# A change to a kernel

A Trainium2 kernel in raw Bass. Each change is traced through the code before it is run; then its result is given, and at the end why.

## The inputs

From the reference program:

~~~python
D_MODEL = 1024
BATCH = 1
SEQ = 512
DEPTH = 2
DEC_BATCH = 8
DEC_SEQ = 8
PAST_LEN = 1024
PAGE_SIZE = 128
HEAD_DIM = 64
MIX_WIDTH = D_MODEL
H_A = (MIX_WIDTH // 2) // HEAD_DIM
D_A = H_A * HEAD_DIM
D_B = MIX_WIDTH - D_A
G_B = 8
DG_B = D_B // G_B
H_C = (MIX_WIDTH // 2) // HEAD_DIM
D_C = H_C * HEAD_DIM
D_D = MIX_WIDTH - D_C
CHUNK = 128
QBLOCK = 128
CONV_W = 3
D_FF = 4 * D_MODEL
N_EVEN = (DEPTH + 1) // 2
N_ODD = DEPTH // 2
EPS = 1e-6
FORGET_BIAS = 2.0
EVEN_WIDTHS = (D_A, D_A, D_A, H_A, D_B, D_B)
ODD_WIDTHS = (D_C, D_C, D_C, D_D, D_D, D_D)
kernel_name = "fox_sgu_stickbreak_shortconv_decoder_step"
~~~

The reference program's inputs, by name, type and shape:

~~~text
x_prompt: float32 [1, 512, 1024]
x_sample: float32 [8, 8, 1024]
cache_fox_k: float32 [1, 80, 128, 8, 64]
cache_fox_v: float32 [1, 80, 128, 8, 64]
cache_fox_logf: float32 [1, 80, 128, 8]
cache_sb_k: float32 [1, 80, 128, 8, 64]
cache_sb_v: float32 [1, 80, 128, 8, 64]
state_conv: float32 [1, 8, 2, 512]
page_table: int32 [8, 8]
g_mix: float32 [2, 1024]
g_mlp: float32 [2, 1024]
g_final: float32 [1024]
w_up: float32 [2, 1024, 4096]
w_down: float32 [2, 4096, 1024]
w_in_even: float32 [1, 1024, 2568]
b_forget: float32 [1, 8]
sgu_g: float32 [1, 512]
sgu_b: float32 [1, 512]
w_spatial: float32 [1, 8, 128, 128]
b_spatial: float32 [1, 8, 128]
w_out_even: float32 [1, 1024, 1024]
w_in_odd: float32 [1, 1024, 3072]
conv_w: float32 [1, 3, 512]
w_out_odd: float32 [1, 1024, 1024]
~~~

## The kernel

This version passes the check below. Parts that the changes do not touch are left out, as marked.

~~~python
import concourse.bass as bass
from concourse import mybir
from contextlib import ExitStack
def trunk(nc, x_prompt, x_sample, cache_fox_k, cache_fox_v, cache_fox_logf, cache_sb_k, cache_sb_v, state_conv,
          page_table, g_mix, g_mlp, g_final, w_up, w_down, w_in_even, b_forget, sgu_g, sgu_b, w_spatial,
          b_spatial, w_out_even, w_in_odd, conv_w, w_out_odd,
          y_prompt, y_sample, p_fox_k, p_fox_v, p_fox_logf, p_sb_k, p_sb_v, p_conv,
          s_fox_k, s_fox_v, s_fox_logf, s_sb_k, s_sb_v, s_conv, s_sgu_v):
    F32, F32R, I32, BF16 = mybir.dt.float32, mybir.dt.float32r, mybir.dt.int32, mybir.dt.bfloat16
    ALU, ACT, AX = mybir.AluOpType, mybir.ActivationFunctionType, mybir.AxisListType
    ds = bass.ds
    P = 128
    NP = x_prompt.shape[1]
    NB, NT = x_sample.shape[0], x_sample.shape[1]
# ... lines 15 to 21 left out
    DA = NH * HD
    CT = DA // P
    POOL = cache_fox_k.shape[1]
    PG = page_table.shape[1]
# ... lines 26 to 33 left out
    NK, NV, NKT = 8, 12, 4
# ... lines 35 to 41 left out
    with ctx:
# ... lines 43 to 67 left out
        after = place("after", [P, P], F32)
# ... lines 69 to 77 left out
        ones_w = ones[:, 0:1].broadcast_to([P, PG * P + NS])
# ... lines 79 to 81 left out
        pages = place("pages", [1, NB * PG], I32)
# ... lines 83 to 87 left out
        D_past = place("D_past", [P, PG, NB, NH], F32)
# ... lines 89 to 109 left out
        lf_raw = place("lf_raw", [NB * PG, P, NH], F32, vr_addr)
        lf_pos = place("lf_pos", [P, NH, NB, PG], F32, vr_addr + 4096)
        lf_suf = place("lf_suf", [P, NH, NB, PG], F32, vr_addr + 6144)
# ... lines 113 to 137 left out
        SP_ = place("SP_", [P, PG * P + NS], F32)
        PTS = place("PTS", [P, PG + 1, P], F32)
        OSB = place("OSB", [P, 2, P], F32)
        KTS = place("KTS", [P, NKT, DA], F32)
        KRX = place("KRX", [P, NK - 2, DA], F32)
        VRX = place("VRX", [P, NV - 8, DA], F32)
        x_addr = at[0]
        NF = place("NF", [P, 2, 2, NP], F32)
        D_T = place("D_T", [NB * NH, PG, P], F32, v_feat_addr + 2 * NP * 4)
        NBI = place("NBI", [P, NB // 2, NS], F32, v_feat_addr + 2 * NP * 4 + PG * P * 4)
        KP = place("KP", [P, 2, 2, NP], F32, x_addr)
        SK = place("SK", [P, PG * P + NS], F32, v_feat_addr + 2 * NP * 4)
# ... lines 150 to 155 left out
        S = {}
# ... lines 157 to 170 left out
        for i in range(NK):
            sems(f"k_in{i}")
        for i in range(NV):
            sems(f"v_in{i}")
        sems("mask_rows", "mask_set", "stored_v", "rec", "srec", "ttr_sample")
        for L in range(2):
            sems(f"nat_turned{L}", f"nat_dve{L}", f"nat_act{L}", f"q_block{L}",
                 f"ring{L}", f"scores{L}", f"page_scored{L}", f"av{L}", f"v_used{L}", f"sample_av{L}",
# ... lines 179 to 196 left out
        dn_v = [w_down[l].rearrange("(g k p) n -> g p k n", p=P, k=KT) for l in range(2)]
        in_v = [w_in_even[0].rearrange("(k p) n -> p k n", p=P), w_in_odd[0].rearrange("(k p) n -> p k n", p=P)]
        out_v = [w_out_even[0].rearrange("(k p) n -> p k n", p=P), w_out_odd[0].rearrange("(k p) n -> p k n", p=P)]
        FCOL = 3 * DA
        cache_k = [cache_fox_k, cache_sb_k]
        cache_v = [cache_fox_v, cache_sb_v]
        MLP_ORDER = [("up", 0), ("up", 1), ("down", 0), ("up", 2), ("down", 1), ("up", 3), ("down", 2), ("down", 3)]
        G_IN, G_OUT, G_MLP = [G_IN0, G_IN1], [G_OUT0, G_OUT1], [G_MLP0, G_MLP1]
        n_b = [2 * CT, 3 * CT]
        G_QKV = [G_IN[L] + n_b[L] for L in range(2)]
        TASKS = [(c, i) for c in range(CT) for i in range(TT - 1, -1, -1)]
        NTASK, NPAGE, PAIRS, SLOTS = len(TASKS), NB * PG, NB // 2, 20
        PPP = 2 * PG
        WID = [(i + 1) * P for c, i in TASKS]
        def page_of(n):
            p, q = divmod(n, PPP)
            hf, q = divmod(q, PG)
            b2, j4 = divmod(q, 4)
            return p, hf, b2, j4
        def page_row(n):
            p, hf, b2, j4 = page_of(n)
            return (2 * p + b2) * PG + hf * 4 + j4
        def extras(L, s):
            p, q = divmod(s, 4)
            if q == 1 and p >= 1:
                return [("sp", p - 1, x) for x in range(3)]
            if q == 2 and p < PAIRS:
                return [("new", p, 0)]
            if q == 3 and p < PAIRS - 1 and L == 0:
                return [("nf", p + 1, 0), ("nf", p + 1, 1)]
            return []
        def ring_order(L):
            order = [("nf", 0, 0), ("nf", 0, 1), ("fn", 0, 0), ("dr", 0, 0), ("dr", 0, 1)] if L == 0 else []
            for s in range(SLOTS + 1):
                if s < NTASK:
                    order.append(("page", 4 * s, 0))
                if 2 <= s < NTASK + 2:
                    order += [("p", s - 2, 0), ("p", s - 2, 1)]
                if s < NTASK:
                    order.append(("page", 4 * s + 1, 0))
                order += extras(L, s)
                if s < NTASK:
                    order += [("page", 4 * s + 2, 0), ("page", 4 * s + 3, 0)]
                if s % 4 == 0 and s >= 8:
                    order.append(("out", s // 4 - 2, 0))
            return order
        def copies_on_act(L, ev):
            kind, a, b = ev
            if kind == "new":
                return L == 1
            return (a if kind == "page" else b) % 2 == (1 if kind == "p" else 0) and kind not in ("out", "fn")
        RING = [ring_order(L) for L in range(2)]
        RING_NO = [{ev: g for g, ev in enumerate(RING[L])} for L in range(2)]
        def ring_copied(L, g):
            on_act = copies_on_act(L, RING[L][g])
            return f"ring_{'act' if on_act else 'dve'}{L}", sum(copies_on_act(L, ev) == on_act for ev in RING[L][:g + 1])
        def ring_bank(L, g):
            return B[2 + g % 4]
# ... lines 255 to 260 stand in the diff
            return 16 * (sum(per) + n // ring + 1)
        LAST_RING = [2 + (len(RING[L]) - 1) % 4 for L in range(2)]
        OUT_BANKS = [[(B[0], B[1]), (B[4], B[5]) if LAST_RING[L] < 4 else (B[2], B[3])] for L in range(2)]
        NG = TT + 1
        N_LFQ = 20
        NAT = [[("g", i) for i in range(TT + 1)] + [("k", i) for i in range(TT + 1)] + [("v", i) for i in range(TT + 1)],
               [("k", i) for i in range(TT + 1)] + [("v", i) for i in range(TT + 1)]]
        def pa_tile(i):
            return PA[:, ds(i, 1), :].rearrange("p o t -> p (o t)")
        def pb_tile(i):
            return PB[:, ds(i, 1), :].rearrange("p o t -> p (o t)")
        def nat_counts(L, kind):
            n = max(n for n, (k, i) in enumerate(NAT[L]) if k == kind) + 1
            return (n + 1) // 2, n // 2
        def nat_src(kind, c, i):
            t = {"k": PA[:, CT + c, :], "v": PA[:, 2 * CT + c, :], "g": PB[:, CT + c, :]}[kind]
            return t[:, i * P:min((i + 1) * P, T)]
        def nat_bank(L, n):
            kind = NAT[L][n][0]
            return B[4 + n % 2] if kind == "g" else B[4 + n % 4] if kind == "k" else B[n % 4]
        def nat_dst(kind, i):
            t = {"k": KN, "v": VN, "g": GN}[kind]
            return t[:, i, :] if i < TT else t[0:NS, i, :]
        N_STORES = 3 + 2
        block = ctx.enter_context(nc.Block())
        @block.sync
        def _(sp):
            for h in range(2):
                cols = slice(h * DM // 2, (h + 1) * DM // 2)
                sp.dma_start(XN[:, 0:TT, cols], x_prompt[0].rearrange("(i p) d -> p i d", p=P)[:, :, cols]).then_inc(S["x_in"], 16)
                sp.dma_start(XN[0:NS, TT, cols], x_sample.rearrange("b t d -> (b t) d")[:, cols]).then_inc(S["x_in"], 16)
                if h == 0:
                    sp.dma_start(vec_rows[0:2 * KT, :], g_mix.rearrange("l (k p) -> (l k) p", p=P)).then_inc(S["vec_in"], 16)
                    sp.dma_start(vec_rows[2 * KT:4 * KT, :], g_mlp.rearrange("l (k p) -> (l k) p", p=P)).then_inc(S["vec_in"], 16)
                    sp.dma_start(vec_rows[4 * KT:5 * KT, :], g_final.rearrange("(k p) -> k p", p=P)).then_inc(S["vec_in"], 16)
                    sp.dma_start(vec_rows[5 * KT:n_vec, :], conv_w[0].rearrange("w (k p) -> (w k) p", p=P)).then_inc(S["vec_in"], 16)
            sp.dma_start(pages[0:1, :], page_table.rearrange("(o a) b -> o (a b)", o=1)).then_inc(S["pt_in"], 16)
            sp.dma_start(bf[:, :], b_forget[0:1, :].partition_broadcast(P)).then_inc(S["small_in"], 16)
            def load_weights(view, col0):
                def body(g, i, u, more):
                    sp.wait_ge(S["w_low"], g + 1)
                    sp.dma_start(WR[u][:, :, :], view[:, :, ds(i * P + col0, P)]).then_inc(S[f"w_loaded{u}"], 16)
                return body
            for L in range(2):
                side = FCOL + (NH if L == 0 else 0)
                for u in range(2):
                    load_weights(in_v[L], side)(G_IN[L] + u, u, u, None)
                if L == 0:
                    sp.dma_start(WF[:, :, :], in_v[0][:, :, FCOL:FCOL + P]).then_inc(S["wf_in"], 16)
                unit_loop(sp, load_weights(in_v[L], side + 2 * P), G_IN[L] + 2, 2)
                if L == 0:
                    for q in range(NPAGE - N_LFQ, NPAGE):
                        v = sp.value_load(pages[0:1, q:q + 1], min_val=0, max_val=POOL - 1)
                        sp.dma_start(lf_raw[q:q + 1, :, :], cache_fox_logf[0][ds(v, 1)]).then_inc(S["lfq_in"], 16)
                unit_loop(sp, load_weights(in_v[L], side + 4 * P), G_IN[L] + 4, n_b[L] - 4)
                unit_loop(sp, load_weights(in_v[L], 0), G_QKV[L], 3 * CT)
                def load_k(n):
                    v = sp.value_load(pages[0:1, page_row(n):page_row(n) + 1], min_val=0, max_val=POOL - 1)
                    if n >= NK:
                        sp.wait_ge(S[f"ring{L}"], RING_NO[L][("page", n - NK, 0)] + 1)
                    elif n == 2:
                        sp.wait_ge(S["stored_kn"], 32 * (L + 1))
                        if L == 0:
                            sp.wait_ge(S["nat_turned0"], NG)
                        else:
                            sp.wait_ge(S["ue_set"], 1)
                    sp.dma_start(k_slot(n), cache_k[L][0][ds(v, 1)].rearrange("o p h d -> (o p) (h d)")
                                 ).then_inc(S[f"k_in{n % NK}"], 16)
                for u in range(2):
                    load_weights(out_v[L], 0)(G_OUT[L] + u, u, u, None)
                for n in range(NPAGE):
                    load_k(n)
                unit_loop(sp, load_weights(out_v[L], 2 * P), G_OUT[L] + 2, KT - 2)
                g = G_MLP[L]
                for kind, grp in MLP_ORDER:
                    view = up_v[L] if kind == "up" else dn_v[L][grp]
                    unit_loop(sp, load_weights(view, grp * DM if kind == "up" else 0), g, KT)
                    g += KT
            for i in (TT, 0, 1, 2, 3):
                if i == TT:
                    sp.wait_ge(S["y_scaled"], 1)
                    sp.dma_start(y_sample.rearrange("b t d -> (b t) d"), XN[0:NS, TT, :]).then_inc(S["y_stored"], 16)
                else:
                    sp.wait_ge(S["y_scaled"], i + 2)
                    sp.dma_start(y_prompt[0].rearrange("(i p) d -> p i d", p=P)[:, i, :], XN[:, i, :]).then_inc(S["y_stored"], 16)
            sp.wait_ge(S["y_stored"], (TT + 1) * 16)
            sp.wait_ge(S["stored"], N_STORES * 16)
            sp.wait_ge(S["stored_kn"], 4 * 16)
            sp.wait_ge(S["stored_v"], 4 * 16)
        @block.gpsimd
        def _(pool):
            g = nc.gpsimd
            g.memset(ident[:], 0.0).then_inc(S["zeroed"], 1)
            pool.wait_ge(S["zeroed"], 1)
            g.affine_select(out=ident[:], in_=ident[:], compare_op=ALU.not_equal, fill=1.0, base=0, pattern=[[-1, P]], channel_multiplier=1).then_inc(S["ident_set"], 1)
            for t in (zero_col, head_rep, step_rep, row_rep, row_neg, mask_f):
                g.memset(t[:], 0.0)
            for t in (ones, upto, after, seq_upto, seq_same):
                last = g.memset(t[:], 1.0)
            last.then_inc(S["zeroed"], 1)
            pool.wait_ge(S["zeroed"], 2)
            sel = g.affine_select
            def step(ins, n=[2]):
                n[0] += 1
                ins.then_inc(S["zeroed"], 1)
                pool.wait_ge(S["zeroed"], n[0])
            sel(out=upto[:], in_=upto[:], compare_op=ALU.is_ge, fill=0.0, base=0, pattern=[[1, P]], channel_multiplier=-1)
            step(sel(out=after[:], in_=after[:], compare_op=ALU.is_gt, fill=0.0, base=0, pattern=[[-1, P]], channel_multiplier=1))
            for h in range(2):
                r = slice(HD * h, HD * h + HD)
                for m, cmp, fill in ((0, ALU.not_equal, 1.0), (1, ALU.is_ge, NEG), (2, ALU.is_gt, NEG)):
                    step(sel(out=mask_f[r, m], in_=mask_f[r, m], compare_op=cmp, fill=fill, base=0, pattern=[[HD, 2], [-1, P]], channel_multiplier=1))
            for p in range(NB // 2):
                step(sel(out=head_rep[:, p], in_=head_rep[:, p], compare_op=ALU.not_equal, fill=1.0, base=-2 * NH * p, pattern=[[-1, NH], [-NH, 2], [0, NT]], channel_multiplier=1))
            step(sel(out=row_rep[:], in_=row_rep[:], compare_op=ALU.not_equal, fill=1.0, base=0, pattern=[[0, NH], [-1, 2 * NT]], channel_multiplier=1))
            for m, cmp in ((0, ALU.is_ge), (1, ALU.is_gt)):
                step(sel(out=row_neg[:, m], in_=row_neg[:, m], compare_op=cmp, fill=NEG, base=0, pattern=[[-NT, 2], [-1, NT]], channel_multiplier=1))
                step(sel(out=row_neg[:, m], in_=row_neg[:, m], compare_op=ALU.is_ge, fill=NEG, base=NT - 1, pattern=[[NT, 2], [0, NT]], channel_multiplier=-1))
            step(sel(out=step_rep[:], in_=step_rep[:], compare_op=ALU.not_equal, fill=1.0, base=0, pattern=[[0, NB], [-1, NT]], channel_multiplier=1))
            step(sel(out=seq_same[:], in_=seq_same[:], compare_op=ALU.is_ge, fill=0.0, base=0, pattern=[[-NT, NB]], channel_multiplier=1))
            sel(out=seq_same[:], in_=seq_same[:], compare_op=ALU.is_ge, fill=0.0, base=NT - 1, pattern=[[NT, NB]], channel_multiplier=-1)
            for t, cmp, rows, base, fill in ((seq_upto, ALU.is_ge, slice(0, NS), 0, 0.0), (seq_upto, ALU.is_ge, slice(NS, P), 0, 0.0)):
                step(sel(out=t[rows], in_=t[rows], compare_op=ALU.is_ge, fill=fill, base=base, pattern=[[-NT, NB], [0, NT]], channel_multiplier=1))
                step(sel(out=t[rows], in_=t[rows], compare_op=cmp, fill=fill, base=base, pattern=[[NT, NB], [1, NT]], channel_multiplier=-1))
            g.drain().then_inc(S["consts"], 1)
            pool.wait_ge(S["pt_in"], 16)
            for q in range(NB * PG - N_LFQ):
                v = pool.value_load(pages[0:1, q:q + 1], min_val=0, max_val=POOL - 1)
                pool.dma_start(lf_raw[q:q + 1, :, :], cache_fox_logf[0][ds(v, 1)]).then_inc(S["lfp_in"], 16)
            def load_v(L, n):
# ... lines 391 to 397 stand in the diff
                        pool.wait_ge(S["mixed"], CT)
                        pool.wait_ge(S["stored"], 16 * 3)
                    else:
                        pool.wait_ge(S["conv_out"], CT)
                    pool.wait_ge(S["stored_kn"], 32 * (L + 1))
                pool.dma_start(v_slot(n), cache_v[L][0][ds(v, 1)].rearrange("o p h d -> (o p) (h d)")
                               ).then_inc(S[f"v_in{n % NV}"], 16)
            for L in range(2):
                tk_p, tk_s = ((p_fox_k, s_fox_k), (p_sb_k, s_sb_k))[L]
                tv_p, tv_s = ((p_fox_v, s_fox_v), (p_sb_v, s_sb_v))[L]
                if L == 0:
                    pool.wait_ge(S["lf_suffixed"], 1)
                    pool.wait_ge(S["d_past"], 1)
                    pool.dma_start(WSN[:, :, :], w_spatial[0].rearrange("g t s -> t g s")).then_inc(S["sgu_in"], 16)
                    pool.dma_start(g_row[:, :], sgu_g[0:1, :].partition_broadcast(P)).then_inc(S["sgu_in"], 16)
                    pool.dma_start(b_row[:, :], sgu_b[0:1, :].partition_broadcast(P)).then_inc(S["sgu_in"], 16)
                    for g8 in range(GB):
                        pool.dma_start(bs_row[HD * (g8 % 2):HD * (g8 % 2) + HD, g8 // 2, :],
                                       b_spatial[0, g8:g8 + 1, :].partition_broadcast(HD)).then_inc(S["sgu_in"], 16)
                    pool.wait_ge(S["f_logf"], 1)
                    pool.dma_start(p_fox_logf[0, 0].rearrange("(i p) h -> p i h", p=P), LF[:, 3, 0:TT, :]).then_inc(S["stored"], 16)
                    pool.dma_start(s_fox_logf[0].rearrange("b t h -> (b t) h"), LF[NS:P, 3, TT, :]).then_inc(S["stored"], 16)
                    pool.wait_ge(S["ln_done"], 1)
                    pool.dma_start(s_sgu_v[0].rearrange("b t d -> (b t) d"), GN[0:NS, TT, :]).then_inc(S["stored"], 16)
                else:
                    pool.wait_ge(S["unit_done"], G_IN1 + 1)
                    pool.dma_start(prev_n[0:2 * NB, :], state_conv[0].rearrange("b r d -> (b r) d")).then_inc(S["state_in"], 16)
                    for n in range(8):
                        load_v(1, n)
                    pool.wait_ge(S["tail_copied"], 1)
                    pool.dma_start(p_conv[0, 0], tail_n[0:2, :]).then_inc(S["stored"], 16)
                    pool.dma_start(s_conv[0].rearrange("b r d -> (b r) d"), tail_n[2:2 + 2 * NB, :]).then_inc(S["stored"], 16)
                pool.wait_ge(S[f"nat_dve{L}"], nat_counts(L, "k")[0])
                pool.wait_ge(S[f"nat_act{L}"], nat_counts(L, "k")[1])
                pool.dma_start(tk_p[0, 0].rearrange("(i p) h d -> p i (h d)", p=P), KN[:, 0:TT, :]).then_inc(S["stored_kn"], 16)
                pool.dma_start(tk_s[0].rearrange("b t h d -> (b t) (h d)"), KN[0:NS, TT, :]).then_inc(S["stored_kn"], 16)
                if L == 0:
                    pool.wait_ge(S["sgu_out"], CT)
                    for n in range(8):
                        load_v(0, n)
                pool.wait_ge(S[f"nat_dve{L}"], nat_counts(L, "v")[0])
                pool.wait_ge(S[f"nat_act{L}"], nat_counts(L, "v")[1])
                pool.dma_start(tv_p[0, 0].rearrange("(i p) h d -> p i (h d)", p=P), VN[:, 0:TT, :]).then_inc(S["stored_v"], 16)
                pool.dma_start(tv_s[0].rearrange("b t h d -> (b t) (h d)"), VN[0:NS, TT, :]).then_inc(S["stored_v"], 16)
                for n in range(8, NPAGE):
                    load_v(L, n)
        @block.scalar
        def _(act):
            A = nc.scalar.activation
            nc.scalar.preload_act_table_set("natural_log_exp_and_others")
            def cut_high(g):
                act.wait_ge(S[f"w_loaded{g % 2}"], 16 * (g // 2 + 1))
                if g > 1:
                    act.wait_ge(S["unit_done"], g)
                A(WH[g % 2][:], WR[g % 2][:], ACT.Copy).then_inc(S["w_high"], 1)
            def next_high(g, u, more):
                if more == "second":
                    cut_high(g + 2)
                if more != "next":
                    return
                act.wait_ge(S[f"w_loaded{1 - u}"], loads_after(g, u))
                act.wait_ge(S["unit_done"], g + 1)
                A(WH[1 - u][:], WR[1 - u][:], ACT.Copy).then_inc(S["w_high"], 1)
            def loads_after(g, u):
                return (g - u) * 8 + (16 if u == 0 else 32)
            def evac_in(tile_of):
                def body(g, i, u, more):
                    next_high(g, u, more)
                return body
            def split_high(z, k):
                gain = vec[:, NORM_G[z] + k:NORM_G[z] + k + 1]
                if z < 4:
                    A(H_OF[z][0][:, k, :], X[:, k, :], ACT.Copy, scale=gain).then_inc(S["h_high"], 1)
                else:
                    A(Y[:, k, :], X[:, k, :], ACT.Copy, scale=gain).then_inc(S["y_gained"], 1)
            def evac_sq(z):
                def body(g, i, u, more):
                    next_high(g, u, more)
                    act.wait_ge(S["evac_dve"], g + 3)
                    split_high(z, i)
                    A(TMP[:, u, :], X[:, i, :], ACT.Square).then_inc(S["x_squared"], 1)
                    if z == 4 and i >= 1:
                        y_natural(i - 1)
                return body
            def y_natural(k):
                act.wait_ge(S["y_turned"], k + 1)
                A(XN[:, 0:TT, k * P:(k + 1) * P], B[4 + 2 * (k % 2)][:, :].rearrange("p (i c) -> p i c", c=P), ACT.Copy)
                A(XN[0:NS, TT, k * P:(k + 1) * P], B[5 + 2 * (k % 2)][0:NS, 0:P], ACT.Copy).then_inc(S["y_copied"], 1)
            def evac_none(g, i, u, more):
                next_high(g, u, more)
            def evac_up(L, grp):
                m0 = L * FG * KT + grp * KT
                def body(g, i, u, more):
                    next_high(g, u, more)
                    act.wait_ge(S["relu_scaled"], i + (m0 + 1))
                    A(TMP[:, u, :], TMP[:, u, :], ACT.Square).then_inc(S["relu_squared"], 1)
                    act.wait_ge(S["relu_squared"], i + (m0 + 1))
                    A(ffH[grp % 2][:, ds(i, 1), :], TMP[:, u, :], ACT.Copy).then_inc(S["ff_high"], 1)
                return body
            def norm(z):
                act.wait_ge(S["rms_mean"], z + 1)
                A(R[:], R[:], ACT.Ln).then_inc(S["rms_ln"], 1)
                act.wait_ge(S["rms_ln"], z + 1)
                A(R[:], R[:], ACT.Exp, scale=-0.5).then_inc(S["rms_scale"], 1)
            act.wait_ge(S["vec_turned"], 2)
            for k in range(KT):
# ... lines 504 to 512 left out
            for L in range(2):
# ... lines 514 to 562 left out
                def copy_ring(*ev):
                    if ev not in RING_NO[L] or not copies_on_act(L, ev):
                        return
                    kind, a, b = ev
                    g = RING_NO[L][ev]
                    bank = ring_bank(L, g)
                    act.wait_ge(S[f"ring{L}"], g + 1)
                    if kind == "new":
                        cols = slice(PG * P, PG * P + NS)
                        A(SP_[:, cols], bank[:, 0:NS], ACT.Sigmoid)
                        done = A(SK[:, cols], bank[:, 0:NS], ACT.Sigmoid, scale=-1.0)
                    elif kind == "page":
# ... lines 575 to 577 left out
                    elif kind == "p":
                        done = A(PT[:, b, 0:WID[a]], bank[:, 0:WID[a]], ACT.Copy)
                    elif kind == "nf":
# ... lines 581 to 583 left out
                    elif kind == "dr":
                        done = A(D_T[:, 4 * b:4 * b + 4, :].rearrange("p j k -> p (j k)"), bank[0:NB * NH, :], ACT.Copy)
                    elif b < 2:
                        done = A(PTS[:, 4 * b:4 * b + 4, :].rearrange("p j r -> p (j r)"), bank[:, :], ACT.Copy)
                    else:
                        done = A(PTS[0:NS, PG, :], bank[0:NS, 0:P], ACT.Copy)
# ... lines 590 to 610 left out
                def sample_half(p, hf):
                    act.wait_ge(S["page_scored1"], PPP * p + PG * (hf + 1))
# ... lines 613 to 620 left out
                def sample_out_high(p):
                    g = RING_NO[L][("out", p, 0)]
                    act.wait_ge(S[f"ring{L}"], g + 1)
# ... lines 624 to 631 left out
                for s in range(SLOTS + 1):
                    p, q = divmod(s, 4)
                    copy_ring("page", 4 * s, 0)
# ... lines 635 to 644 left out
                    copy_ring("page", 4 * s + 1, 0)
                    for ev in extras(L, s):
                        copy_ring(*ev)
                    copy_ring("page", 4 * s + 2, 0)
                    if 2 <= s < NTASK + 2:
                        out_high(s - 2)
                    copy_ring("page", 4 * s + 3, 0)
# ... lines 652 to 689 left out
        def _(dve):
# ... lines 691 to 719 left out
            def evac_add(z, banks=None):
                def body(g, i, u, more):
                    next_low(g, u, more)
                    dve.wait_ge(S["unit_done"], g + 2)
                    for h in range(2):
                        x = X[:, ds(i, 1), h * TH:(h + 1) * TH].rearrange("p o t -> p (o t)")
# ... lines 726 to 733 left out
            def evac_up(L, grp, b0=0, z=None):
                m0 = L * FG * KT + grp * KT
                def body(g, i, u, more):
# ... lines 737 to 745 left out
                    V.tensor_tensor(ffL[grp % 2][:, ds(i, 1), :], TMP[:, u, :].unsqueeze(1),
                                    ffH[grp % 2][:, ds(i, 1), :].bitcast(F32), ALU.subtract).then_inc(S["evac_dve"], 1)
# ... lines 748 to 768 left out
            for L in range(2):
# ... lines 770 to 784 left out
                if L == 0:
# ... lines 786 to 797 left out
                    V.memset(lf_suf[:, :, :, PG - 1:PG], 0.0).then_inc(S["lf_suffix_step"], 1)
                    for j in range(PG - 2, -1, -1):
                        dve.wait_ge(S["lf_suffix_step"], PG - 1 - j)
                        V.tensor_tensor(lf_suf[:, :, :, j], lf_suf[:, :, :, j + 1], lf_pos[:, :, :, j + 1], ALU.add).then_inc(S["lf_suffix_step"], 1)
                    dve.wait_ge(S["lf_suffix_step"], PG)
# ... lines 803 to 811 left out
                    V.tensor_copy(D_past[:].rearrange("p j b h -> p h b j"),
                                  B7[:, :].rearrange("p (h b j) -> p h b j", h=NH, j=PG)).then_inc(S["d_past"], 1)
# ... lines 814 to 947 left out
                def copy_ring(*ev):
                    if ev not in RING_NO[L] or copies_on_act(L, ev):
                        return
                    kind, a, b = ev
                    g = RING_NO[L][ev]
                    bank = ring_bank(L, g)
                    dve.wait_ge(S[f"ring{L}"], g + 1)
                    if kind == "page":
# ... lines 956 to 958 left out
                    elif kind == "p":
                        done = V.tensor_copy(PT[:, b, 0:WID[a]], bank[:, 0:WID[a]])
                    elif kind == "new":
                        name, count = ring_copied(0, RING_NO[0][("fn", 0, 0)])
                        dve.wait_ge(S[name], count)
                        dve.wait_ge(S["half_read0"], 2 * a + 1)
                        done = V.tensor_tensor_reduce(out=SP_[:, PG * P:PG * P + NS], in0=bank[:, 0:NS], in1=NBI[:, a, :], scale=-1.0, scalar=stat[:, 12:13],
                                                      op0=ALU.add, op1=ALU.min, accum_out=stat[:, 13:14])
                    elif kind == "nf":
                        done = V.tensor_copy(NF[:, a % 2, b, :], bank[:, :])
                    elif kind == "fn":
                        done = V.tensor_tensor(NBI[:], bank[:, 0:NS].unsqueeze(1).broadcast_to([P, PAIRS, NS]), late_neg[:, 0], ALU.add)
                    elif kind == "dr":
# ... lines 972 to 975 left out
                def prompt_shift(k):
                    n, (c, i) = WID[k], TASKS[k]
                    dve.wait_ge(S["scores0"], k + 1)
                    for e in range(2):
                        name, count = ring_copied(0, RING_NO[0][("nf", c, e)])
                        dve.wait_ge(S[name], count)
# ... lines 982 to 1010 left out
                def sample_shift(p, hf):
                    dve.wait_ge(S["page_scored0"], PPP * p + PG * (hf + 1))
                    if hf == 1:
                        name, count = ring_copied(0, RING_NO[0][("new", p, 0)])
                        dve.wait_ge(S[name], count)
# ... lines 1016 to 1023 left out
                n_past, n_all = PG * P, PG * P + NS
# ... lines 1025 to 1040 left out
                def sample_out_low(p):
                    g = RING_NO[L][("out", p, 0)]
# ... lines 1043 to 1054 left out
                for s in range(SLOTS + 1):
                    p, q = divmod(s, 4)
# ... lines 1057 to 1069 left out
                    elif 1 <= s <= NTASK:
                        scan_keep(s - 1, 0)
                    copy_ring("page", 4 * s + 1, 0)
# ... lines 1073 to 1084 left out
                    copy_ring("page", 4 * s + 3, 0)
# ... lines 1086 to 1125 left out
        def _(pe):
# ... lines 1127 to 1210 left out
            for L in range(2):
# ... lines 1212 to 1231 left out
                if L == 0:
                    M(B[6][:, 0:4 * NT], row_rep[:].rearrange("p h r -> p (h r)"), row_neg[:].rearrange("p m b t -> p (m b t)"),
                      start=True, stop=True).then_inc(S["mask_rows"], 1)
                    pe.wait_ge(S["lfp_in"], 16 * (NB * PG - N_LFQ))
                    pe.wait_ge(S["lfq_in"], 16 * N_LFQ)
                    for h in range(NH):
                        last = TR(B[7][:, h * NB * PG:(h + 1) * NB * PG], lf_raw[:, :, h], ident[0:NB * PG, 0:NB * PG])
# ... lines 1239 to 1263 left out
                            M(B[5][:, i * NH:(i + 1) * NH], (upto if ii == i else ones)[:], LF[:, 3, ii, :], start=(ii == 0), stop=(ii == i))
                    M(B[5][0:NS, 64:64 + NH], seq_upto[NS:P].rearrange("p b t -> p (b t)"), LF[NS:P, 3, TT, :],
                      start=True, stop=True).then_inc(S["F_sums"], 1)
                    pe.wait_ge(S["sgu_in"], 16 * (3 + GB))
                    pe.wait_ge(S["d_past"], 1)
                    for g in range(GB):
                        last = TR(B[6 + g // 4][:, (g % 4) * P:(g % 4 + 1) * P], WSN[:, g, :], ident[:])
                    last.then_inc(S["ws_turned"], 1)
                    unit_loop(pe, unit(HH, HL), G_QKV[0] + 6, 2)
                    pe.wait_ge(S["ws_masked"], 1)
                    M(B[4][0:NS, 0:GB * NT], step_rep[:].rearrange("p b t -> p (b t)"), WST[0:NT, :, 0:NT], start=True, stop=True).then_inc(S["rep_done"], 1)
                    unit_loop(pe, unit(HH, HL), G_QKV[0] + 8, 2)
                    pe.wait_ge(S["bd_set"], 1)
                    turn_keys()
                    pe.wait_ge(S["ln_done"], 1)
                    def mix(c):
                        if c >= 2:
                            pe.wait_ge(S["sgu_step"], c - 1)
                        for e in range(2):
                            g = 2 * c + e
                            r = slice(HD * e, HD * e + HD)
                            for i in range(TT):
                                M(B[4 + 2 * (c % 2)][r, i * P:(i + 1) * P], GN[:, i, g * HD:(g + 1) * HD], WST[:, g, :], start=True, stop=True)
                            last = M(B[5 + 2 * (c % 2)][r, 0:NS], GN[0:NS, TT, g * HD:(g + 1) * HD],
                                     WBD[:, g].rearrange("p b t -> p (b t)"), start=True, stop=True)
                        last.then_inc(S["mixed"], 1)
                    mix(0)
                    mix(1)
                    unit_loop(pe, unit(HH, HL), G_QKV[0] + 10, 2)
                    mix(2)
                    mix(3)
                else:
                    unit_loop(pe, unit(HH, HL), G_QKV[1], 2)
                    pe.wait_ge(S["state_in"], 16)
                    for c in range(CT):
                        last = TR(B[4][:, c * 2 * NB:(c + 1) * 2 * NB], prev_n[0:2 * NB, c * P:(c + 1) * P], ident[0:2 * NB, 0:2 * NB])
                    last.then_inc(S["state_turned"], 1)
                    unit_loop(pe, unit(HH, HL), G_QKV[1] + 2, 2)
                    pe.wait_ge(S["tail_set"], 1)
                    for c in range(CT):
                        last = TR(B[5][0:2 + 2 * NB, c * P:(c + 1) * P], tail[:, c, :], ident[:])
                    last.then_inc(S["tail_turned"], 1)
                    unit_loop(pe, unit(HH, HL), G_QKV[1] + 4, 6)
                    turn_keys()
                    unit_loop(pe, unit(HH, HL), G_QKV[1] + 10, 2)
                pe.wait_ge(S["evac_dve"], G_OUT[L] + 2)
                natural((NG if L == 0 else 0) + NG, len(NAT[L]), 4)
                pe.wait_ge(S[f"q_block{L}"], 1)
                pe.wait_ge(S[f"nat_dve{L}"], nat_counts(L, "v")[0])
                pe.wait_ge(S[f"nat_act{L}"], nat_counts(L, "v")[1])
                def ring(*ev):
                    g = RING_NO[L][ev]
                    if g >= 4:
                        name, count = ring_copied(L, g - 4)
                        pe.wait_ge(S[name], count)
                    return ring_bank(L, g)
                def copied(*ev):
                    name, count = ring_copied(L, RING_NO[L][ev])
                    pe.wait_ge(S[name], count)
                def turn_page(n):
                    bank = ring("page", n, 0)
                    pe.wait_ge(S[f"k_in{n % NK}"], landed(L, n, NK))
                    for c in range(CT):
                        done = TR(bank[:, c * P:(c + 1) * P], k_slot(n)[:, c * P:(c + 1) * P], ident[:])
                    done.then_inc(S[f"ring{L}"], 1)
                def page_scores(n):
                    p, hf, b2, j4 = page_of(n)
                    copied("page", n, 0)
                    if b2 == 0 and j4 == 0 and n >= PG:
                        pe.wait_ge(S[f"half_read{L}"], 2 * p + hf)
                    if b2 == 0 and j4 == 0 and L == 0:
                        copied("dr", 0, hf)
                        M(B[6][:, :], head_rep[:, p, :], D_T[:, 4 * hf:4 * hf + 4, :].rearrange("p j k -> p (j k)"), start=True, stop=False)
                    for c in range(CT):
                        done = M(B[6][32 * c:32 * c + 32, j4 * P:(j4 + 1) * P], QZ[:, c, p, b2, :], KTS[:, n % NKT, c * P:(c + 1) * P],
                                 start=(L == 1 and b2 == 0 and j4 == 0), stop=(b2 == 1 and j4 == 3))
                    done.then_inc(S[f"page_scored{L}"], 1)
                def new_scores(p):
                    out = ring("new", p, 0)[:, 0:NS]
                    for b2 in range(2):
                        for c in range(CT):
                            done = M(out[32 * c:32 * c + 32, :], QZ[:, c, p, b2, :], PA[:, CT + c, NP:T], start=(b2 == 0), stop=(L == 0 and b2 == 1))
                    if L == 1:
                        done = M(out, ident_b[:], late_neg[:, 1, p, :], start=False, stop=True)
                    done.then_inc(S[f"ring{L}"], 1)
                def prompt_scores(k):
                    c, i = TASKS[k]
                    n = WID[k]
                    if k >= 1:
                        pe.wait_ge(S["scores_read0" if L == 0 else "probs_raw1"], k)
                    for e in range(2):
                        r = slice(HD * e, HD * e + HD)
                        M(B[e][:, 0:n], PA[r, c, i * P:(i + 1) * P], PA[r, CT + c, 0:n], start=True, stop=False)
                    for h in range(2):
                        for e in range(2):
                            r = slice(HD * e, HD * e + HD)
                            done = M(B[e][:, i * P:n], pick_half[r, h, :], neg_late[L][r, h, :], start=False, stop=(h == 1))
                    done.then_inc(S[f"scores{L}"], 1)
                def turn_probs(k, e):
                    bank = ring("p", k, e)
                    pe.wait_ge(S[f"probs{L}"], k + 1)
                    for j in range(WID[k] // P):
                        done = TR(bank[:, j * P:(j + 1) * P], PP[:, k % 2, e, j * P:(j + 1) * P], ident[:])
                    done.then_inc(S[f"ring{L}"], 1)
                def prompt_av(k):
                    c, i = TASKS[k]
                    copied("p", k, 0)
                    copied("p", k, 1)
                    if k >= 1:
                        pe.wait_ge(S[f"o_low{L}"], k)
                    if k >= 6:
                        pe.wait_ge(S[f"o_copied{L}"], (k - 2) // 4)
                    for j in range(i + 1):
                        for e in range(2):
                            done = M(B[7][HD * e:HD * e + HD, 0:P], VN[:, j, c * P + HD * e:c * P + HD * e + HD], PT[:, e, j * P:(j + 1) * P],
                                     start=(j == 0), stop=(j == i))
                    done.then_inc(S[f"av{L}"], 1)
                def turn_bias(kind, a, b):
                    bank = ring(kind, a, b)
                    if kind == "nf":
                        for j in range(TT):
                            done = TR(bank[:, j * P:(j + 1) * P], F_neg[:, j, 2 * a + b:2 * a + b + 1].broadcast_to([P, P]), ident[:])
                    elif kind == "fn":
                        done = TR(bank[:, 0:NS], Fn_neg[:].rearrange("p h r -> p (h r)"), ident[0:NS, 0:NS])
                    else:
                        for j in range(4):
                            src = D_past[:, 4 * b + j].rearrange("p b h -> p (b h)")
                            done = TR(bank[0:NB * NH, j * P:(j + 1) * P], src, ident[:])
                    done.then_inc(S[f"ring{L}"], 1)
                def turn_sample_probs(p, x):
                    bank = ring("sp", p, x)
                    pe.wait_ge(S[f"sample_probs{L}"], p + 1)
                    if x < 2:
                        for j in range(4):
                            done = TR(bank[:, j * P:(j + 1) * P], SP_[:, (4 * x + j) * P:(4 * x + j + 1) * P], ident[:])
                    else:
                        done = TR(bank[0:NS, 0:P], SP_[:, PG * P:PG * P + NS], ident[:])
                    done.then_inc(S[f"ring{L}"], 1)
                def sample_av(p, b2, prompts):
                    if b2 == 0:
                        for x in range(3):
                            copied("sp", p, x)
                    if prompts > 0:
                        pe.wait_ge(S[f"o_low{L}"], min(prompts, NTASK))
                    out = B[7][:, P + b2 * P:2 * P + b2 * P]
                    for j in range(PG):
                        n = PPP * p + PG * b2 + j
                        pe.wait_ge(S[f"v_in{n % NV}"], landed(L, n, NV))
                        for c in range(CT):
                            done = M(out[32 * c:32 * c + 32, :], PTS[:, j, 32 * c:32 * c + 32], v_slot(n)[:, c * P:(c + 1) * P], start=(j == 0), stop=False)
                        done.then_inc(S[f"v_used{L}"], 1)
                    for c in range(CT):
                        done = M(out[32 * c:32 * c + 32, :], PTS[0:NS, PG, 32 * c:32 * c + 32], VN[0:NS, TT, c * P:(c + 1) * P], start=False, stop=True)
                    done.then_inc(S[f"sample_av{L}"], 1)
                def turn_out(p):
                    bank = ring("out", p, 0)
                    pe.wait_ge(S[f"o_copied{L}"], p + 1)
                    for b2 in range(2):
                        done = TR(bank[:, b2 * P:(b2 + 1) * P], OSB[:, b2, :], ident[:])
                    done.then_inc(S[f"ring{L}"], 1)
                if L == 0:
                    turn_bias("nf", 0, 0)
                    turn_bias("nf", 0, 1)
                    turn_bias("fn", 0, 0)
                    for hf in range(2):
                        turn_bias("dr", 0, hf)
                for s in range(SLOTS + 1):
                    p, q = divmod(s, 4)
                    if s < NTASK:
                        turn_page(4 * s)
                    if 2 <= s < NTASK + 2:
                        turn_probs(s - 2, 0)
                        turn_probs(s - 2, 1)
                    if 1 <= s <= NTASK:
                        page_scores(4 * s - 1)
                    if s < NTASK:
                        prompt_scores(s)
                        turn_page(4 * s + 1)
                        page_scores(4 * s)
                    if s == 4 * PAIRS + 1:
                        pe.wait_ge(S["w_low"], G_OUT[L] + 4)
                        pe.wait_ge(S["evac_dve"], G_OUT[L] + 2)
                        pe.wait_ge(S["sgu_low" if L == 0 else "conv_low"], CT)
                        pe.wait_ge(S["scores_read0" if L == 0 else "probs_raw1"], NTASK)
                        out_chunks(G_OUT[L], OUT_BANKS[L][0], 0, range(CT, KT), True, False)
                    for ev in extras(L, s):
                        if ev[0] == "sp":
                            turn_sample_probs(ev[1], ev[2])
                        elif ev[0] == "new":
                            new_scores(ev[1])
                        else:
                            turn_bias(*ev)
                    if s < NTASK:
                        turn_page(4 * s + 2)
                        page_scores(4 * s + 1)
                    if q == 2 and 1 <= p <= PAIRS:
                        sample_av(p - 1, 0, s - 2)
                    if 2 <= s < NTASK + 2:
                        prompt_av(s - 2)
                    if s < NTASK:
                        turn_page(4 * s + 3)
                        page_scores(4 * s + 2)
                    if q == 3 and 1 <= p <= PAIRS:
                        sample_av(p - 1, 1, s - 1)
                    if q == 0 and p >= 2:
                        turn_out(p - 2)
                for g in range(len(RING[L]) - 4, len(RING[L]) - 1):
                    name, count = ring_copied(L, g)
                    pe.wait_ge(S[name], count)
                out_chunks(G_OUT[L], OUT_BANKS[L][1], 1, range(CT, KT), True, False)
                pe.wait_ge(S[f"o_low{L}"], NTASK)
                name, count = ring_copied(L, len(RING[L]) - 1)
                pe.wait_ge(S[name], count)
# ... lines 1477 to 1525 left out
~~~

## The check

Each version is built for the chip and then run in the instruction-level simulator with its race detector on. The run must end, and the outputs must be finite and agree with the reference within bounds. A version can fail by a data race, a semaphore race, a deadlock, NaN or inf, wrong values, a read of memory that it has not written, or a refusal by the build. The simulator fills memory that was never written with NaN and refuses most reads of bytes that still belong to an earlier tile.

## Change 1, to the kernel above

~~~diff
--- before.py
+++ after.py
@@ -255,6 +255,8 @@
         def k_slot(n):
             return KR2[:, n % NK, :] if n % NK < 2 else KRX[:, n % NK - 2, :]
         def v_slot(n):
+            if n >= NPAGE - 4:
+                return KRX[:, n - (NPAGE - 4), :]
             return VR8[:, n % NV, :] if n % NV < 8 else VRX[:, n % NV - 8, :]
         def landed(L, n, ring):
             per = [len(range(n % ring, NPAGE, ring)) for _ in range(L)]
@@ -391,7 +393,9 @@
                 p, q = divmod(n, PPP)
                 row = 2 * p * PG + q
                 v = pool.value_load(pages[0:1, row:row + 1], min_val=0, max_val=POOL - 1)
-                if n >= NV:
+                if n >= NPAGE - 4:
+                    pool.wait_ge(S[f"ring{L}"], RING_NO[L][("page", n - 2, 0)] + 1)
+                elif n >= NV:
                     pool.wait_ge(S[f"v_used{L}"], n - NV + 1)
                 elif n == 8:
                     if L == 0:
~~~

### Trace

1. The diff, hunk by hunk.
 - `v_slot(n)`: for `n >= NPAGE - 4` the slot becomes `KRX[:, n - (NPAGE - 4), :]` instead of a `VR8` slot. Both the pool DMA and the PE read in `sample_av` use it.
 - `load_v`: for the same n, the wait on `v_used{L}` is replaced by a wait on `ring{L}` for event `("page", n - 2, 0)`. The increment on `v_in{n % NV}` is unchanged.

2. Numbers. NB = 8, PG = 1024/128 = 8, so NPAGE = 64, PPP = 16 and PAIRS = 4. CT = 4 and TT = 4, so NTASK = 16. NK = 8 and NV = 12. The changed pages are n = 60, 61, 62, 63, going to KRX 0, 1, 2, 3. KRX is `[P, NK - 2, DA]`, which is six slots, each as wide as a V page. The indices are in bounds. The dtype is F32 and the DMA writes SBUF, so the operand is legal.

3. Does the new target still hold a K page? `k_slot(n)` gives `KRX[:, n % 8 - 2]`. KRX 0 is last loaded by K 58 (58 % 8 = 2), KRX 1 by K 59, KRX 2 by K 60 and KRX 3 by K 61. V 60 waits for page 58, V 61 for 59, V 62 for 60 and V 63 for 61. Each wait is `RING_NO + 1`, and `turn_page` increments `ring{L}` on its last transpose, which was issued after the PE waited for `k_in`. The K bytes have landed and been read, so both WAR and WAW close.

4. Can the next layer's K loads hit KRX while V 60..63 of layer 0 is unread? The first KRX load of layer 1 is n = 2, behind `stored_kn >= 64`. Those stores follow layer 1's turned keys, which the PE produces after all of layer 0's `sample_av`. That closes. Whether another buffer shares KRX's bytes late in the slots lies in lines left out.

5. Deadlock? Page 58 is turned at s = 14, page 59 at s = 14, and pages 60 and 61 at s = 15. `sample_av(3, 1)`, which reads V 56..63, comes at s = 19. No turn depends on V 60..63, so no cycle appears here.

6. What did the removed wait carry besides the slot? Formerly V 60 waited for `v_used{L} >= 49`, meaning the PE had passed its wait for V 48 and used it. V 48 and V 60 both increment `v_in0`, since 48 % 12 = 60 % 12 = 0. Likewise 49/61 share `v_in1`, 50/62 share `v_in2`, and 51/63 share `v_in3`.

7. What now orders V 60 after V 48? On the pool queue the preceding load is V 59, which waits for `v_used >= 48`. That covers V 0..47 only and is met at the end of `sample_av(2, 1)` at s = 15. All of K 58..61 are turned before that point, so the new ring waits add nothing beyond it. V 48 itself was issued after `v_used >= 37`, during `sample_av(2, 0)` at s = 14. No wait on `v_in0` lies between the issue of V 48 and the issue of V 60.

8. The consumer: `sample_av(3, 0)` at s = 18 does `pe.wait_ge(S["v_in0"], landed(L, 48, 12))`. In layer 0, `48 // 12 + 1 = 5`, so the value is 80. V 0, 12, 24 and 36 bring 64, V 48 brings 80 and V 60 brings 96. With V 60 in flight from s = 15, its increments can arrive before the wait for 80 has passed. The wait can then be met by a mix of V 48's and V 60's engine increments.

9. Does the queue order rescue it? The Trainium skill's DMA page says DMAs through the same engine or queue are not ordered in completion. It also says that two in flight sharing one semaphore let a wait pass before the earlier one has fully landed. So pool issue order does not close the question. Layer 1 repeats it with a count raised by the six loads of residue 0.

10. A check on a middle trip for contrast: V 30 waits for `v_used >= 19`, so V 18, its partner on `v_in6`, has been awaited and used. Only the last four lose this property.

11. Weighing. Slots, bounds and K hazards hold, and no hang is visible. The fault is that the increments of V 60..63 are unordered with the PE waits for V 48..51. This stands in the program order on every schedule, whether or not stale bytes are actually read. A detector of ambiguous semaphore waits should stop at `v_in0`; stale V data would be a consequence of the same fault. The forecast is a semaphore race.

Verdict before the run: it fails with a semaphore race (chance of passing: 10 in 100).

### Result

The version failed with a semaphore race.

~~~text
SemaphoreRace: PE (I-12311) waits for semaphore $190 v_in0 >= 80, which can be met by Pool (I-4521) (incremented it to 80) and also by Pool (I-4701) (incremented it to 96): on hardware the wait may pass after either.
~~~

## Trying a fix

Step 8 found it: PE's `v_in0 >= 80` for V 48 can be met by Pool's increment to 96 from V 60. V 60..63 need completion counts apart from `v_in0`..`v_in3`. Pool's finished `lfp_in` supplies one while keeping the early loads; `landed` must drop them from V totals.

~~~diff
--- before.py
+++ after.py
@@ -260,5 +260,6 @@
             return VR8[:, n % NV, :] if n % NV < 8 else VRX[:, n % NV - 8, :]
         def landed(L, n, ring):
-            per = [len(range(n % ring, NPAGE, ring)) for _ in range(L)]
+            stop = NPAGE - 4 if ring == NV else NPAGE
+            per = [len(range(n % ring, stop, ring)) for _ in range(L)]
             return 16 * (sum(per) + n // ring + 1)
         LAST_RING = [2 + (len(RING[L]) - 1) % 4 for L in range(2)]
@@ -406,5 +407,5 @@
                     pool.wait_ge(S["stored_kn"], 32 * (L + 1))
                 pool.dma_start(v_slot(n), cache_v[L][0][ds(v, 1)].rearrange("o p h d -> (o p) (h d)")
-                               ).then_inc(S[f"v_in{n % NV}"], 16)
+                               ).then_inc(S["lfp_in" if n >= NPAGE - 4 else f"v_in{n % NV}"], 16)
             for L in range(2):
                 tk_p, tk_s = ((p_fox_k, s_fox_k), (p_sb_k, s_sb_k))[L]
@@ -1413,5 +1414,8 @@
                     for j in range(PG):
                         n = PPP * p + PG * b2 + j
-                        pe.wait_ge(S[f"v_in{n % NV}"], landed(L, n, NV))
+                        if n >= NPAGE - 4:
+                            pe.wait_ge(S["lfp_in"], 16 * (NPAGE - N_LFQ + 4 * (L + 1)))
+                        else:
+                            pe.wait_ge(S[f"v_in{n % NV}"], landed(L, n, NV))
                         for c in range(CT):
                             done = M(out[32 * c:32 * c + 32, :], PTS[:, j, 32 * c:32 * c + 32], v_slot(n)[:, c * P:(c + 1) * P], start=(j == 0), stop=False)
~~~

`lfp_in` ends its first use at 704, awaited by PE before any page is turned. The four tail loads bring 768, then 832 in layer 1, and each wait needs all four. Layer 1's loads follow layer 0's waits through `ring1`. Every V residue now has five loads per layer, so layer 1 starts from 80. The remaining risks are a left-out wait on these semaphores and a left-out tensor sharing `KRX`; both seem less likely than a pass. Chance of passing: 84 in 100.

The patched version passed the check.

The run confirms that counting V 60..63 on `lfp_in` removes the semaphore race and that the totals 768 and 832 let the kernel finish; no chip ran it. The patch cures the fault and keeps the `KRX` slots and ring waits. It gives up separate completion: V 60 is used only once V 63 has landed too. That no left-out line waits on these semaphores was a guess. No hunk was tested alone.

## Why change 1 failed

For a wait for at least a count of DMA increments, an increment it did not count is safe only when ordered after the wait or after the increments that it counted. Before the change `v_used{L} >= n - NV + 1` gave the first order. The ring wait proves that a K page was read, but not that the PE has passed its waits for V 48..51.

A chip could be harmed (not run): the Trainium skill's DMA page says two DMAs in flight on one semaphore let a wait pass before the earlier has landed, so the PE could read a stale slot.

The trace in hindsight. Steps 6 to 8 decided it, and they hold: the shared semaphore, the queue's weaker guarantee and the later wait. The result agrees with step 9: issue order on the Pool queue does not protect the wait. Step 4 left a possible overlap of `KRX` with other buffers to left-out lines, and relied on `turn_keys`, whose body is left out. The first message bears on neither, but the patched version passed with V 60..63 still in the same `KRX` slots.

To carry over. When a wait in front of a DMA load is replaced, check whether the old one also ordered that load's increments on a shared completion semaphore. The new wait must still place them after the consumer's earlier wait, or after the increments which that wait counts; otherwise the load can, for example, be given another semaphore for which one of these orders holds.
